# A change to a kernel

A Trainium2 kernel in raw Bass. Each change is traced through the code before it is run; then its result is given, and at the end why.

## The inputs

From the reference program:

~~~python
D_MODEL = 1024
BATCH = 1
SEQ = 1024
DEPTH = 1
HEAD_DIM = 64
N_Q_HEADS = D_MODEL // HEAD_DIM
N_KV_HEADS = N_Q_HEADS // 4
GQA_GROUP = N_Q_HEADS // N_KV_HEADS
ATTN_WIDTH = N_Q_HEADS * HEAD_DIM
KV_WIDTH = N_KV_HEADS * HEAD_DIM
WINDOW = 128
BLOCK = 128
CONV_WIDTH = D_MODEL
CONV_K = 3
D_FF = -(-8 * D_MODEL // (3 * 256)) * 256
SPLIT_SIZES = (ATTN_WIDTH, KV_WIDTH, KV_WIDTH, CONV_WIDTH, CONV_WIDTH, CONV_WIDTH, D_MODEL, D_MODEL)
IN_WIDTH = sum(SPLIT_SIZES)
SPLIT_POINTS = np.cumsum(SPLIT_SIZES)[:-1].tolist()
ALPHA = (2.0 * DEPTH) ** 0.25
BETA = (8.0 * DEPTH) ** -0.25
LN_EPS = 1e-5
NEG_INF = -1e30
kernel_name = "hybrid_shortconv_swa_sink_alibi_deepnorm"
_drawn_inputs = setup_inputs
def setup_inputs(seed: int = 0) -> dict:
    key = jax.random.key(seed)
    ks = jax.random.split(key, 13)
    f32 = jnp.float32
    x = jax.random.normal(ks[0], (BATCH, SEQ, D_MODEL), f32)
    w_in = jax.random.normal(ks[1], (DEPTH, D_MODEL, IN_WIDTH), f32) * D_MODEL ** -0.5
    conv_w = jax.random.normal(ks[2], (DEPTH, CONV_K, CONV_WIDTH), f32) * CONV_K ** -0.5
    attn_sinks = jax.random.normal(ks[3], (DEPTH, N_Q_HEADS), f32) * 0.5
    w_out = jax.random.normal(ks[4], (DEPTH, D_MODEL, D_MODEL), f32) * (D_MODEL ** -0.5 * BETA)
    ln1_g = 1.0 + 0.02 * jax.random.normal(ks[5], (DEPTH, D_MODEL), f32)
    ln1_b = 0.02 * jax.random.normal(ks[6], (DEPTH, D_MODEL), f32)
    w_gate = jax.random.normal(ks[7], (DEPTH, D_MODEL, D_FF), f32) * D_MODEL ** -0.5
    w_up = jax.random.normal(ks[8], (DEPTH, D_MODEL, D_FF), f32) * D_MODEL ** -0.5
    w_down = jax.random.normal(ks[9], (DEPTH, D_FF, D_MODEL), f32) * (D_FF ** -0.5 * BETA)
    ln2_g = 1.0 + 0.02 * jax.random.normal(ks[10], (DEPTH, D_MODEL), f32)
    ln2_b = 0.02 * jax.random.normal(ks[11], (DEPTH, D_MODEL), f32)
    return {"x": x, "w_in": w_in, "conv_w": conv_w, "attn_sinks": attn_sinks, "w_out": w_out,
            "ln1_g": ln1_g, "ln1_b": ln1_b, "w_gate": w_gate, "w_up": w_up, "w_down": w_down,
            "ln2_g": ln2_g, "ln2_b": ln2_b}
def setup_inputs(seed=0):
    import zlib
    import numpy as np
    out = dict(_drawn_inputs(seed))
    spreads = {}
    factors = {'attn_sinks': 7.906, 'ln2_g': 2.923, 'ln2_b': 2.83}
    for name, (base, spread) in spreads.items():
        noise = np.random.default_rng([zlib.crc32(name.encode()), seed]).standard_normal(out[name].shape)
        drawn = base * np.exp(spread * noise) if base else spread * noise
        out[name] = __import__('jax').numpy.asarray(drawn.astype(out[name].dtype))
    for name, factor in factors.items():
        out[name] = (out[name] * factor).astype(out[name].dtype)
    return out
~~~

## The kernel

This version passes the check below. Parts that the changes do not touch are left out, as marked.

~~~python
from contextlib import ExitStack
import numpy as np
import concourse.bass as bass
from concourse import mybir
F32 = mybir.dt.float32
F32R = mybir.dt.float32r
ALU = mybir.AluOpType
ACT = mybir.ActivationFunctionType
AX_X = mybir.AxisListType.X
P = 128
D = 1024
S = 1024
DT = D // P
HALF = 512
HD = 64
NQ, NKV = 16, 4
G = NQ // NKV
NB = S // P
DFF = 2816
FT = DFF // P
NG = FT // 2
# ... lines 22 to 24 left out
SCALE = HD ** -0.5
COL_Q, COL_K, COL_V = 0, D, D + NKV * HD
COL_CB = COL_V + NKV * HD
COL_CC, COL_CH, COL_GC, COL_GA = (COL_CB + D * n for n in (1, 2, 3, 4))
# ... lines 29 to 35 stand in the diff
def conv_table(c):
# ... lines 37 to 75 stand in the diff
    [(unit_end(last_unit(t - 2)) + 0.2, "weight", t) for t in range(2, len(HEAD_TILES))],
# ... lines 77 to 111 stand in the diff
PAIRS = 2 * (NG - 1)
FIRST_HIGH, SECOND_SUM, SECOND_LOW, THIRD_DIFF, FIRST_LOW, FIRST_SUM, FOURTH_DIFF = range(7)
U2, U3, UP0, GATE0, HID0, LOW0, UP1, PART1, SUM1, GATE1, HID1, LOW1 = range(1, 13)
STEPS_OF = 12
SOFT = 4
def turned(n, kb):
    return 0 if n == 0 else 2 * n - 1 + kb
NTURN = 2 * NB - 1
def build(nc, x, w_in, conv_w, sinks, w_out, ln1_g, ln1_b, w_gate, w_up, w_down, ln2_g, ln2_b, out):
    ctx = ExitStack()
    with ctx:
        def sem(name):
            return ctx.enter_context(nc.semaphore(name))
        def sb(stack, name, shape, dt=F32):
            return stack.enter_context(nc.sbuf_tensor(name, shape, dt))
        act_hi = sb(ctx, "act_hi", [P, DT, S], F32R)
        act_lo = sb(ctx, "act_lo", [P, DT, S], F32R)
        res = sb(ctx, "res", [P, DT, S])
# ... lines 130 to 148 left out
        with ExitStack() as st:
            c_sum = sb(st, "c_sum", [P, 2, HALF])
            cu_st = sb(st, "cu_st", [P, 2, HALF])
            cu3 = sb(st, "cu3", [P, HALF])
            ct = sb(st, "ct", [P, 2, HALF])
# ... lines 154 to 156 left out
            vst = sb(st, "vst", [P, NKV, NB * HD])
# ... lines 158 to 160 left out
            for i in (FIRST_SUM, SECOND_SUM, SECOND_LOW, THIRD_DIFF):
                x_form[i] = (sb(st, f"x{i}_hi", [P, 4, HALF], F32R), sb(st, f"x{i}_lo", [P, 4, HALF], F32R))
        with ExitStack() as st:
            tgc = sb(st, "tgc", [P, S])
            sb(st, "to_head", [P, 104])
            pt_hi = sb(st, "pt_hi", [P, 2, G * P], F32R)
            pt_lo = sb(st, "pt_lo", [P, 2, G * P], F32R)
            exps = sb(st, "exps", [P, G * 2 * P + 1])
# ... lines 169 to 175 stand in the diff
            bias = sb(st, "bias", [P, G, 2 * P])
            sc = sb(st, "sc", [P, G, 2 * P + 1])
            sb(st, "to_values", [P, 120])
            vs = sb(st, "vs", [P, NB, 2 * HD], F32R)
# ... lines 180 to 189 left out
        with ExitStack() as st:
            acc = sb(st, "acc", [P, HALF])
            sq_acc = sb(st, "sq_acc", [P, 2, HALF])
# ... lines 193 to 202 left out
        with ExitStack() as st:
            m_hi, m_lo = [], []
            for h in range(2):
                m_hi.append(sb(st, f"m_hi{h}", [P, DT, HALF], F32R))
                m_lo.append(sb(st, f"m_lo{h}", [P, DT, HALF], F32R))
# ... lines 208 to 213 left out
        a3_hi = sb(late, "a3_hi", [P, 4, HALF], F32R)
        a3_lo = sb(late, "a3_lo", [P, 4, HALF], F32R)
# ... lines 216 to 218 left out
        a1_hi = sb(late, "a1_hi", [P, 4, HALF], F32R)
        a1_lo = sb(late, "a1_lo", [P, 4, HALF], F32R)
        a2_hi = sb(late, "a2_hi", [P, 4, HALF], F32R)
        a2_lo = sb(late, "a2_lo", [P, 4, HALF], F32R)
        hid_hi = sb(late, "hid_hi", [P, 2, S], F32R)
# ... lines 224 to 229 stand in the diff
        scores_ps = ps[:, SCORE:SCORE + 2, :].rearrange("p b (g k) -> p (b g) k", k=2 * P)
        x_in = [sem(f"x_in{i}") for i in range(NB)]
        params_in = sem("params_in")
# ... lines 233 to 241 left out
        c_sum_s, c_ph, c_pl, c_prod = sem("conv_w_sum"), sem("conv_w_hi"), sem("conv_w_lo"), sem("conv_product")
        c_s1, c_tanh, c_pair = sem("conv_first_copied"), sem("conv_tanh"), sem("conv_pair_step")
        k_copied, v_copied, v_turned, v_kept = sem("k_copied"), sem("v_copied"), sem("v_turned"), sem("v_kept")
        prep_act, prep_dve = sem("head_prep_act"), sem("head_prep_dve")
        q_hi_s, q_lo_s = sem("q_hi_done"), sem("q_lo_done")
        ga_s, gc_s = sem("ga_tanh_done"), sem("gc_tanh_done")
        conv_s = sem("conv_step")
        scores_s, soft_s, exp_s = sem("scores_done"), sem("softmax_step"), sem("exp_done")
        turn_s, pt_hi_s, pt_lo_s = sem("probs_turned"), sem("pt_hi_done"), sem("pt_lo_done")
        values_s, olo_s, o_s = sem("values_done"), sem("o_lo_copied"), sem("o_step")
# ... lines 252 to 280 left out
        def fp(ap):
            return ap.bitcast(F32)
        def folded(ap):
            return ap.rearrange("p (a b) -> p b a", a=2)
# ... lines 285 to 351 left out
        MEAN, VAR, INV = 6, 7, 5
# ... lines 353 to 362 left out
        def _(sp):
# ... lines 364 to 445 left out
            last = (NG - 2) // 2
# ... lines 447 to 463 left out
        def _(pool):
# ... lines 465 to 480 left out
            def low_part(count, slot):
                pool.wait_ge(w_hi_s, count)
                pool.tensor_tensor(w_lo[:, slot], raw[:, slot], fp(w_hi[:, slot]), ALU.subtract).then_inc(w_lo_s, 1)
# ... lines 484 to 497 left out
            def conv_weights(c):
                def landed(which):
                    pool.wait_ge(c_in[which], 16 * (c + 1))
                def low(j):
# ... lines 502 to 506 left out
                    pool.tensor_tensor(wide(ring(w_lo, n)), src, fp(wide(ring(w_hi, n))),
                                       ALU.subtract).then_inc(c_pl, 1)
# ... lines 509 to 513 left out
                pool.tensor_tensor(c_sum[:, 1], c_sum[:, 0], wide(block_raw(A11)), ALU.subtract).then_inc(c_sum_s, 1)
# ... lines 515 to 517 left out
                pool.tensor_tensor(wide(block_raw(A21)), wide(block_raw(A11)), wide(block_raw(A21)),
                                   ALU.subtract).then_inc(c_sum_s, 1)
# ... lines 520 to 522 left out
                pool.tensor_tensor(c_sum[:, 1], wide(block_raw(A12)), c_sum[:, 1], ALU.subtract).then_inc(c_sum_s, 1)
                low(FIRST_SUM)
                low(FOURTH_DIFF)
                pool.wait_ge(c_pl, 7 * c + 7)
# ... lines 527 to 533 stand in the diff
            def ffn_low_part(s):
                pool.wait_ge(fw_hi_s, s + 1)
                pool.tensor_tensor(ffn_lo(s), ffn_raw(s), fp(ffn_hi(s)), ALU.subtract).then_inc(fw_lo_s, 1)
# ... lines 537 to 553 left out
            def out_low_part(v):
                pool.wait_ge(w_hi_s, IN_TILES + v + 1)
                pool.tensor_tensor(out_lo(v), raw[:, v % 2], fp(out_hi(v)), ALU.subtract).then_inc(w_lo_s, 1)
# ... lines 557 to 657 left out
        def _(act):
# ... lines 659 to 719 left out
            def conv_pair_act(c):
                two = CONV_PAIRS[c][0] == "gc"
                more = c + 1 < NCP
                act.wait_ge(c_prod, 7 * c + 1)
                if c:
                    act.wait_ge(c_pair, conv_step(c - 1, "gate0" if CONV_PAIRS[c - 1][0] == "cc" else "hid0"))
# ... lines 726 to 732 left out
                if two:
                    act.wait_ge(c_prod, 7 * c + FIRST_LOW + 1)
                    act.activation(tokens(ct[:, 0]), bank_of(BX), ACT.Tanh, scale=0.5).then_inc(c_tanh, 1)
# ... lines 736 to 738 left out
                if two:
                    act.wait_ge(c_pair, conv_step(c, "sum1"))
                    act.activation(ct[:, 1], cu_st[:, 1], ACT.Tanh, scale=0.5).then_inc(c_tanh, 1)
                if more:
                    conv_high(c + 1, 3)
            for c in range(NCP):
                conv_pair_act(c)
            def head_weight(t):
                if t == 0:
                    free, count = c_prod, 7 * (NCP - 1) + 5
                elif t == 1:
                    free, count = c_prod, 7 * NCP
                else:
                    free, count = unit_s, 2 * PRO_TILES + last_unit(t - 2) + 1
                high_part(16 * ((PRO_TILES + t) // 2 + 1), t % 2, free, count)
            def head_unit(u):
                tile, h = UNITS[u]
                k, kind, j = HEAD_TILES[tile]
                bank = bank_of(head_bank(u))
                act.wait_ge(unit_s, 2 * PRO_TILES + u + 1)
                if kind == "q":
                    if k:
                        act.wait_ge(scores_s, NB * (k - 1) + 4 * (h + 1))
                    for e in range(2):
                        rows = slice(e * HD, (e + 1) * HD)
                        act.activation(tokens(q_st[rows, 2 * j + e, half(h)]), bank[rows],
                                       ACT.Copy).then_inc(q_hi_s, 1)
                elif kind == "ga":
                    if k:
# ... lines 768 to 775 stand in the diff
                act.wait_ge(soft_s, SOFT * b + 2)
                for g in range(G):
                    if g:
                        act.wait_ge(exp_s, G * b + g)
                    act.activation(prob_and_sink(g, lo), sc[:, g, lo:], ACT.Exp, bias=neg_m[:, g:g + 1], scale=-1.0,
                                   accum_out=rsum[:, g:g + 1]).then_inc(exp_s, 1)
            def keys_high(k):
                if k:
                    act.wait_ge(scores_s, NB * k)
                else:
                    act.wait_ge(k_copied, 4)
                rows = slice((k % 2) * HD, (k % 2 + 1) * HD)
# ... lines 788 to 798 stand in the diff
                for kb in range(1 if n == 0 else 0, 2):
                    act.wait_ge(turn_s, k * NTURN + (turned(n, kb) + 1))
                    act.activation(pt_hi[:, kb], ps[:, TURN + kb, :], ACT.Copy).then_inc(pt_hi_s, 1)
            def values_low(b):
                act.wait_ge(values_s, b + 1)
                if b:
                    act.wait_ge(o_s, 3 * b)
                act.activation(o_lo[:], ps[HD:P, OUT, :], ACT.Copy).then_inc(olo_s, 1)
            def mixer_high(h, m):
                act.activation(m_hi[h][:, m], res[:, m, half(h)], ACT.Copy, scale=0.5).then_inc(m_hi_s, 1)
            def ffn_high_part(s, free, count):
                act.wait_ge(fw_in[s], 16)
                act.wait_ge(free, count)
                act.activation(ffn_hi(s), ffn_raw(s), ACT.Copy).then_inc(fw_hi_s, 1)
            def squares(q, ms=range(DT)):
                for m in ms:
# ... lines 815 to 817 left out
                    elif q and m >= 6:
                        act.wait_ge((even_s, odd_s)[m % 2], 4)
                    elif m >= 2 and 3 * q + (m - 2) // 2:
# ... lines 821 to 823 left out
            def root(q):
                act.wait_ge(stat_s, 3 * q + 2)
                act.activation(std[:], ps[:, VAR, 0:4], ACT.Sqrt, bias=eps[:]).then_inc(std_s, 1)
            def norm_high(q, ms):
                for m in ms:
                    act.wait_ge(norm_s, 8 * q + m + 1)
                    act.activation(act_hi[:, m, half(q)], res[:, m, half(q)], ACT.Identity,
                                   bias=lnb[:, m:m + 1]).then_inc(n_hi_s, 1)
            def out_high_part(v):
# ... lines 833 to 839 stand in the diff
                elif step == "weight":
                    head_weight(n)
                elif step == "out_weight":
                    if n < 2:
                        high_part(16 * ((IN_TILES + n) // 2 + 1), n, unit_s,
                                  2 * PRO_TILES + last_unit(len(HEAD_TILES) - 2 + n) + 1)
                    else:
                        out_high_part(n)
                elif step == "exp":
                    exponents(n)
                elif step == "turn":
                    probs_high(n)
                elif step == "values":
                    values_low(n)
                elif step == "keys":
                    keys_high(n)
                elif step == "value_rows":
                    value_rows_high(n)
                elif step == "mix_first":
                    if n in (0, 6):
                        act.wait_ge(merge_s, 2 * (NKV - 1) + (n == 6))
                    if n == 0:
                        act.wait_ge(prep_dve, 8 * NKV)
                    mixer_high(0, n)
                else:
                    if n == 0:
                        act.wait_ge(scores_s, NKV * NB)
                    if n == 6:
                        act.wait_ge(merge_s, 2 * NKV)
# ... lines 869 to 1012 left out
        def _(dve):
            dve.wait_ge(tables, 9)
            for i in range(16):
# ... lines 1016 to 1021 left out
                dve.tensor_tensor(act_lo[dst], ps[:, 4 + i % 4, :].rearrange("p (c s) -> p c s", c=4),
                                  fp(act_hi[dst]), ALU.subtract).then_inc(x_lo_s, 1)
            def keep_values(i):
# ... lines 1025 to 1027 left out
                for e in range(2):
                    dst = vst[:, 2 * j + e, 4 * HD * h:4 * HD * (h + 1)].rearrange("p (b d) -> p b d", b=4)
                    dve.tensor_copy(dst, src[:, e]).then_inc(v_kept, 1)
            def form(t):
# ... lines 1032 to 1038 left out
                dve.tensor_tensor(one, res[:, t, q1], res[:, t, q0], ALU.subtract).then_inc(xf_s, 1)
                dve.wait_ge(xf_s, 4 * t + 1)
                dve.tensor_tensor(two, res[:, 4 + t, q1], one, ALU.subtract).then_inc(xf_s, 1)
                dve.wait_ge(xf_s, 4 * t + 2)
                dve.tensor_tensor(four, res[:, 4 + t, q0], two, ALU.subtract).then_inc(xf_s, 1)
                dve.tensor_tensor(three, res[:, 4 + t, q1], res[:, t, q1], ALU.subtract).then_inc(xf_s, 1)
                for n, (i, src) in enumerate(((FIRST_SUM, one), (SECOND_SUM, two), (SECOND_LOW, four),
# ... lines 1046 to 1048 left out
                    dve.tensor_tensor(lo[:, t], src, fp(hi[:, t]), ALU.subtract).then_inc(xf_lo_s, 1)
# ... lines 1050 to 1056 left out
            keep_values(3)
            dve.wait_ge(params_in, 16 * 6)
            dve.wait_ge(xf_s, 16)
# ... lines 1060 to 1065 stand in the diff
                    dve.wait_ge(c_pair, conv_step(c, name) - back)
                def taps(h):
                    y = res[:, j, half(h)]
                    done(f"gate{h}")
                    dve.tensor_scalar(y, u_pad[:, h * HALF:(h + 1) * HALF], cw[:, j, 0:1], None,
                                      ALU.mult).then_inc(c_pair, 1)
                    for t in (1, 2):
                        done(f"taps{h}", 3 - t)
                        dve.scalar_tensor_tensor(out=y, in0=u_pad[:, h * HALF + t:(h + 1) * HALF + t],
                                                 scalar=cw[:, j, t:t + 1], in1=y, op0=ALU.mult,
                                                 op1=ALU.add).then_inc(c_pair, 1)
# ... lines 1077 to 1082 left out
                dve.tensor_tensor(u2, u1, y_b, ALU.add).then_inc(c_pair, 1)
                product_done(THIRD_DIFF)
                dve.tensor_tensor(u3t, u1, y_b, ALU.add).then_inc(c_pair, 1)
                done("u3")
# ... lines 1087 to 1093 stand in the diff
                    dve.tensor_tensor(y, y, cu_st[:, 0], ALU.mult).then_inc(c_pair, 1)
                else:
                    product_done(FIRST_LOW)
                    done("up0")
                    dve.tensor_tensor(tokens(u_pad[:, 2:2 + HALF]), u1, x_b, ALU.mult).then_inc(c_pair, 1)
                    taps(0)
                product_done(FIRST_SUM)
                dve.tensor_tensor(u3t, u3t, z_b, ALU.add).then_inc(c_pair, 1)
                dve.tensor_tensor(u2, u2, z_b, ALU.add).then_inc(c_pair, 1)
                product_done(FOURTH_DIFF)
                done("part1")
# ... lines 1105 to 1111 stand in the diff
                    dve.tensor_tensor(y, y, cu3[:], ALU.mult).then_inc(c_pair, 1)
                else:
                    done("sum1")
                    dve.tensor_tensor(u_pad[:, 2 + HALF:2 + S], cu_st[:, 1], cu3[:], ALU.mult).then_inc(c_pair, 1)
                    taps(1)
            for c in range(NCP):
                conv_pair(c)
            dve.wait_ge(c_pair, CONV_STEPS)
            def mixer_low(h, m):
                dve.wait_ge(m_hi_s, DT * h + m + 1)
# ... lines 1122 to 1128 stand in the diff
                                      ALU.subtract).then_inc(prep_dve, 1)
            def bias_of(k):
                if k:
                    dve.wait_ge(soft_s, SOFT * NB * k)
                for g in range(G):
                    slope = float(np.float32(2.0 ** (-8.0 * (G * k + g + 1) / NQ)))
                    dve.scalar_tensor_tensor(out=bias[:, g], in0=negdist[:], scalar=slope, in1=mask[:],
                                             op0=ALU.mult, op1=ALU.add).then_inc(prep_dve, 1)
# ... lines 1137 to 1145 stand in the diff
                bank, cols, n = bank_of(head_bank(u)), half(h), kind_count(u)
                if kind == "q":
                    for e in range(2):
                        rows, other = slice(e * HD, (e + 1) * HD), slice((1 - e) * HD, (2 - e) * HD)
                        dve.wait_ge(q_hi_s, 2 * n)
                        dve.tensor_tensor(tokens(q_st[other, 2 * j + e, cols]), bank[rows],
                                          tokens(fp(q_st[rows, 2 * j + e, cols])), ALU.subtract).then_inc(q_lo_s, 1)
                elif kind == "gc":
                    y = res[:, 2 * k + 1, cols]
                    dve.wait_ge(gc_s, n)
                    dve.scalar_tensor_tensor(out=y, in0=tgc[:, cols], scalar=1.0, in1=y, op0=ALU.add,
                                             op1=ALU.mult).then_inc(conv_s, 1)
# ... lines 1158 to 1171 stand in the diff
                                         in1=bias[:, :, lo:], op0=ALU.mult, op1=ALU.subtract).then_inc(soft_s, 1)
                soft_done(b, 1)
                dve.tensor_reduce(neg_m[:], sc[:, :, lo:], AX_X, ALU.min).then_inc(soft_s, 1)
# ... lines 1175 to 1182 left out
            def probs_low(b):
                k, n = b // NB, b % NB
                for kb in range(1 if n == 0 else 0, 2):
                    dve.wait_ge(pt_hi_s, k * NTURN + (turned(n, kb) + 1))
                    dve.tensor_tensor(pt_lo[:, kb], ps[:, TURN + kb, :], fp(pt_hi[:, kb]),
                                      ALU.subtract).then_inc(pt_lo_s, 1)
            def gate_attention(b):
# ... lines 1190 to 1195 left out
                for e in range(2):
                    dve.tensor_tensor(o_sum[e * HD:(e + 1) * HD], o_ps[:, e], lo[:, e], ALU.add).then_inc(o_s, 1)
# ... lines 1198 to 1201 left out
            def x_sum(h, m):
                dve.wait_ge(m_lo_s, DT * h + m + 1)
                dve.tensor_tensor(res[:, m, half(h)], fp(act_hi[:, m, half(h)]), fp(act_lo[:, m, half(h)]),
                                  ALU.add).then_inc(xsum_s, 1)
# ... lines 1206 to 1222 left out
            def norm_low(q, m):
                dve.wait_ge(n_hi_s, 8 * q + m + 1)
                dve.scalar_tensor_tensor(out=act_lo[:, m, half(q)], in0=res[:, m, half(q)], scalar=lnb[:, m:m + 1],
                                         in1=fp(act_hi[:, m, half(q)]), op0=ALU.add,
                                         op1=ALU.subtract).then_inc(n_lo_s, 1)
# ... lines 1228 to 1246 left out
            for step, n in DVE_STEPS:
                if step == "unit":
                    head_unit(n)
                elif step == "scores":
                    softmax(n)
                elif step == "exp":
                    normalise(n)
                elif step == "turn":
                    probs_low(n)
                elif step == "values":
                    gate_attention(n)
                elif step == "keys":
                    keys_low(n)
                elif step == "bias":
                    bias_of(n)
                elif step == "value_rows":
                    value_rows_low(n)
                elif step == "mix_first":
# ... lines 1265 to 1279 stand in the diff
                if v == DT + 3:
                    invert(0)
                if v == DT + 4:
                    normalise_half(0, range(4))
                if v == DT + 5:
                    normalise_half(0, range(4, DT), 6, lambda: out_sum(OUT_TILES - 2))
# ... lines 1286 to 1294 left out
            def hidden_low(h, t):
                dve.wait_ge(silu_s, 4 * h + 2 * t + 2)
                dve.scalar_tensor_tensor(out=hid_lo[:, t, half(h)], in0=u_st[:, t], scalar=0.5,
                                         in1=fp(hid_hi[:, t, half(h)]), op0=ALU.mult,
                                         op1=ALU.subtract).then_inc(hid_s, 1)
# ... lines 1300 to 1302 left out
            def token_sums(t):
                if t:
                    dve.wait_ge(alo_s, 2 * t)
                dve.tensor_tensor(u3[:], res[:, t, half(1)], res[:, t, half(0)], ALU.subtract).then_inc(asum_s, 1)
                dve.wait_ge(asum_s, 3 * t + 1)
                dve.scalar_tensor_tensor(out=w_sum[:, 0], in0=res[:, 4 + t, half(1)], scalar=lnb[:, 4 + t:5 + t],
                                         in1=u3[:], op0=ALU.add, op1=ALU.subtract).then_inc(asum_s, 1)
# ... lines 1310 to 1312 left out
                dve.scalar_tensor_tensor(out=fourth[:, t * HALF:(t + 1) * HALF], in0=res[:, 4 + t, half(0)],
                                         scalar=lnb[:, 4 + t:5 + t], in1=w_sum[:, 0], op0=ALU.add,
                                         op1=ALU.subtract).then_inc(asum_s, 1)
            def token_lows(t):
                dve.wait_ge(ahi_s, 2 * t + 1)
                dve.tensor_tensor(a1_lo[:, t], u3[:], fp(a1_hi[:, t]), ALU.subtract).then_inc(alo_s, 1)
                dve.wait_ge(ahi_s, 2 * t + 2)
                dve.tensor_tensor(a2_lo[:, t], w_sum[:, 0], fp(a2_hi[:, t]), ALU.subtract).then_inc(alo_s, 1)
# ... lines 1321 to 1373 left out
            def pair(i, c, down=None):
# ... lines 1375 to 1423 left out
            last = (NG - 2) // 2
# ... lines 1425 to 1474 left out
        def _(pe):
            def low_last(bank, w_h, w_l, a_hi, a_lo, tiles, ready, low):
# ... lines 1477 to 1481 left out
                for t in range(tiles):
                    last = pe.matmul(bank, w_l(t), folded(a_hi(t)), start=False, stop=(t == tiles - 1))
                return last
            def product(bank, w_h, w_l, a_hi, a_lo, tiles, ready=None):
                for t in range(tiles):
# ... lines 1487 to 1491 left out
                    last = pe.matmul(bank, w_l(t), hi, start=False, stop=(t == tiles - 1))
# ... lines 1493 to 1500 left out
            def turn_x(i):
# ... lines 1502 to 1505 left out
                for c in range(4):
                    last = pe.transpose(ps[:, 4 + i % 4, blk(c)], xs[:, st, blk(4 * cg + c)], ident[:])
                last.then_inc(x_turned, 1)
            def turn_v(i):
# ... lines 1510 to 1512 left out
                for b in range(4):
                    last = pe.transpose(ps[:, 3 + i % 2, blk(b)], u_pad[:, 2 + (i % 2) * HALF + b * P:2 + (i % 2) * HALF + (b + 1) * P],
# ... lines 1515 to 1556 left out
            def conv_product(c, j):
                n = 7 * c + j
                pe.wait_ge(c_pl, n + 1)
                if j == FIRST_HIGH:
                    if c:
                        pe.wait_ge(c_pair, conv_step(c - 1, "gate0"))
                    else:
                        pe.wait_ge(k_copied, 2)
                elif j == SECOND_SUM:
                    if c:
                        pe.wait_ge(c_pair, conv_step(c - 1, "sum1"))
# ... lines 1568 to 1570 left out
                elif j == SECOND_LOW and c == 0:
                    pe.wait_ge(v_kept, 8)
                elif j == FIRST_SUM and c == 0:
                    pe.wait_ge(k_copied, 4)
                elif j == THIRD_DIFF:
                    pe.wait_ge(c_pair, conv_step(c, "u2"))
                elif j == FIRST_LOW:
                    pe.wait_ge(c_s1, c + 1)
                elif j == FOURTH_DIFF:
                    pe.wait_ge(c_pair, conv_step(c, "u3"))
                bank = {FIRST_HIGH: BX, SECOND_SUM: BY, SECOND_LOW: BW, THIRD_DIFF: BY, FIRST_LOW: BX, FIRST_SUM: BZ,
                        FOURTH_DIFF: BY}[j]
                out, on = ps[:, bank, :], j in (THIRD_DIFF, FIRST_LOW)
                for t in range(4):
                    hi, lo = ring(w_hi, n)[:, t], ring(w_lo, n)[:, t]
                    b_hi, b_lo = (folded(ap) for ap in x_right(j, t))
                    pe.matmul(out, hi, b_hi, start=(t == 0 and not on), stop=False, skip_group_check=True)
                    pe.matmul(out, hi, b_lo, start=False, stop=False, skip_group_check=True)
                    last = pe.matmul(out, lo, b_hi, start=False, stop=(t == 3), skip_group_check=True)
                last.then_inc(c_prod, 1)
            for c in range(NCP):
                for j in range(7):
                    conv_product(c, j)
# ... lines 1594 to 1600 stand in the diff
                if b:
                    pe.wait_ge(soft_s, SOFT * (b - 1) + 1)
                keys = slice(max(n - 1, 0) * P, (n + 1) * P)
                for g in range(G):
                    dst = scores_ps[:, g, (P if n == 0 else 0):]
                    pe.matmul(dst, q_st[:, g, blk(n)], ks_hi[:, keys], start=True, stop=False)
                    last = pe.matmul(dst, q_st[:, g, blk(n)], ks_lo[:, keys], start=False, stop=True)
                last.then_inc(scores_s, 1)
            def turn_probs(b):
# ... lines 1610 to 1613 left out
                for kb in range(1 if n == 0 else 0, 2):
                    for g in range(G):
                        last = pe.transpose(ps[:, TURN + kb, blk(g)], prob[:, g, blk(kb)], ident[:])
                    last.then_inc(turn_s, 1)
            def values(b):
# ... lines 1619 to 1631 stand in the diff
            attend = {"scores": scores, "turn": turn_probs, "values": values}
            def attention_in(first):
                return {at - first: (lambda step=step, b=b: attend[step](b)) for at, step, b in PE_STEPS
                        if first <= at < first + 8}
            for u, (tile, h) in enumerate(UNITS):
                if u == 0:
                    pe.wait_ge(c_pair, conv_step(NCP - 1, "gate0"))
                elif u == 1:
                    pe.wait_ge(c_pair, conv_step(NCP - 1, "sum1"))
                elif u >= 3:
                    pe.wait_ge(*consumed(u - 3))
                slot, hook = tile % 2, weave(attention_in(unit_end(u - 1)))
                count = PRO_TILES + tile + 1
                if h == 0:
                    pe.wait_ge(w_hi_s, count)
                    low_last(ps[:, head_bank(u), :], lambda t: w_hi[:, slot, t], lambda t: w_lo[:, slot, t],
                             lambda t: act_hi[:, t, half(0)], lambda t: act_lo[:, t, half(0)], DT, hook,
                             lambda: pe.wait_ge(w_lo_s, count)).then_inc(unit_s, 1)
                else:
                    project(slot, h, head_bank(u), hook).then_inc(unit_s, 1)
            def mean(q):
                pe.wait_ge(acc_s, 7 * (q + 1))
                pe.matmul(ps[:, MEAN, :], mean_of[:], acc[:], start=True, stop=True).then_inc(stat_s, 1)
            def variance(q):
                pe.wait_ge(even_s, 3 * (q + 1))
                pe.wait_ge(odd_s, 3 * (q + 1))
                for b in range(4):
                    for part in range(2):
                        last = pe.matmul(ps[:, VAR, b:b + 1], sq_acc[:, part, blk(b)], mean_of[:, 0:1],
                                         start=(part == 0), stop=(part == 1))
                last.then_inc(stat_s, 1)
            def spread(q):
                pe.wait_ge(inv_s, q + 1)
                for b in range(4):
                    last = pe.matmul(ps[:, INV, blk(b)], inv[:, b:b + 1].broadcast_to([P, P]), ident[:],
                                     start=True, stop=True)
                last.then_inc(stat_s, 1)
            def project_out(h, v, at={}):
                if v >= OB:
                    pe.wait_ge(res_s, v - OB + 1)
                elif v < 3:
                    pe.wait_ge(*consumed(len(UNITS) - 3 + v))
# ... lines 1674 to 1720 left out
            def pair_product(i, c, j):
# ... lines 1722 to 1738 left out
                for t in range(4):
# ... lines 1740 to 1743 left out
                    last = pe.matmul(out, lo, b_hi, start=False, stop=(t == 3), skip_group_check=True)
# ... lines 1745 to 1763 left out
            def last_rows(i):
# ... lines 1765 to 1772 left out
                for b in range(2):
# ... lines 1774 to 1777 left out
                    for t in range(2):
# ... lines 1779 to 1781 left out
                        last = pe.matmul(bank, hid_lo[:, t, blk(i)], w_h, start=False, stop=(t == 1))
# ... lines 1783 to 1799 left out
~~~

## The check

Each version is built for the chip and then run in the instruction-level simulator with its race detector on. The run must end, and the outputs must be finite and agree with the reference within bounds. A version can fail by a data race, a semaphore race, a deadlock, NaN or inf, wrong values, a read of memory that it has not written, or a refusal by the build. The simulator fills memory that was never written with NaN and refuses most reads of bytes that still belong to an earlier tile. The race detector takes semaphore waits and drains, with what follows from them, as order. Queue order serves between TensorE's matmuls and transposes, except in the row-tile case below; on another engine it does not order a compute instruction's write after an earlier compute instruction's read, whatever the distance. It also counts as data races, when nothing orders them, two engines on one PSUM bank and 32-partition quadrant, reads included; two matmuls from different row tiles of one tiling mode into one bank and quadrant; and two Pool instructions in which different Q7 cores both read or both write the same 16 partitions, the cores being counted from each operand's start partition. A wait on an engine's compute instruction covers its earlier compute instructions. Most reads of SBUF or PSUM bytes last written under another tensor's name are refused, padding included.

## Change 1, to the kernel above

~~~diff
--- before.py
+++ after.py
@@ -29,7 +29,10 @@
 PRO_TILES = 4
 PRO_UNITS = [(0, 0), (1, 0), (0, 1), (1, 1), (2, 0), (2, 1), (3, 0), (3, 1)]
 COLS = {"q": COL_Q, "ga": COL_GA, "cc": COL_CC, "ch": COL_CH, "cb": COL_CB, "gc": COL_GC}
-CONV_PAIRS = [pair for k in range(NKV) for pair in (("cc", "ch", 2 * k), ("gc", "cb", 2 * k), ("cc", "ch", 2 * k + 1))]
+PLAIN = (0, 1, 2, 3)
+CONV_PAIRS = []
+for _j in range(DT):
+    CONV_PAIRS += [("cc", "ch", _j)] + ([("gc", "cb", _j)] if _j % 2 == 0 or _j // 2 not in PLAIN else [])
 NCP = len(CONV_PAIRS)
 CONV_A = {"u2": 1, "u3": 2, "up0": 3, "gate0": 4, "taps0": 7, "up1": 8, "part1": 9, "sum1": 10, "gate1": 11, "taps1": 14}
 CONV_B = {"u2": 1, "u3": 2, "up0": 3, "gate0": 4, "hid0": 5, "up1": 6, "part1": 7, "sum1": 8, "gate1": 9, "hid1": 10}
@@ -37,39 +40,44 @@
     return CONV_A if CONV_PAIRS[c][0] == "cc" else CONV_B
 def conv_step(c, name):
     return sum(max(conv_table(b).values()) for b in range(c)) + conv_table(c)[name]
-CONV_STEPS = conv_step(NCP - 1, "taps1")
+CONV_STEPS = conv_step(NCP - 1, "taps1" if CONV_PAIRS[-1][0] == "cc" else "hid1")
 HEAD_TILES = [(0, "q", 0), (0, "q", 1)]
 for _k in range(NKV):
-    HEAD_TILES += [(_k, "ga", 0), (_k, "ga", 1), (_k, "gc", 1), (_k, "cb", 1)]
+    HEAD_TILES += [(_k, "ga", 0), (_k, "ga", 1)] + ([(_k, "gc", 1), (_k, "cb", 1)] if _k in PLAIN else [])
     if _k < NKV - 1:
         HEAD_TILES += [(_k + 1, "q", 0), (_k + 1, "q", 1)]
 IN_TILES = PRO_TILES + len(HEAD_TILES)
 OUT_TILES = 2 * DT
 UNITS = [(0, 0), (0, 1), (1, 0), (1, 1)]
 for _k in range(NKV):
-    _i = 2 + 6 * _k
-    UNITS += [(_i, 0), (_i + 1, 0), (_i, 1), (_i + 1, 1), (_i + 2, 0), (_i + 2, 1), (_i + 3, 0), (_i + 3, 1)]
+    _i = HEAD_TILES.index((_k, "ga", 0))
+    UNITS += [(_i, 0), (_i + 1, 0), (_i, 1), (_i + 1, 1)]
+    if _k in PLAIN:
+        UNITS += [(_i + 2, 0), (_i + 2, 1), (_i + 3, 0), (_i + 3, 1)]
+        _i += 2
     if _k < NKV - 1:
-        UNITS += [(_i + 4, 0), (_i + 5, 0), (_i + 4, 1), (_i + 5, 1)]
+        UNITS += [(_i + 2, 0), (_i + 3, 0), (_i + 2, 1), (_i + 3, 1)]
 PRE = 4
-TURN_OF = 96
+STEP = [12 if _k in PLAIN else 8 for _k in range(NKV)]
+TURN_AT = [sum(8 * n for n in STEP[:_k]) for _k in range(NKV)]
 def kind_count(u):
     return sum(HEAD_TILES[t][1] == HEAD_TILES[UNITS[u][0]][1] for t, _ in UNITS[:u + 1])
 def last_unit(tile):
     return max(u for u, (t, _) in enumerate(UNITS) if t == tile)
 def unit_end(u):
     return 8 * (u + 1 - PRE)
-def block_at(b, later):
-    return TURN_OF * (b // NB) + 12 * (b % NB) + later
-LAST_TURN = TURN_OF * (NKV - 1)
+def block_at(b, later, later_of_short=None):
+    k = b // NB
+    return TURN_AT[k] + STEP[k] * (b % NB) + (later if STEP[k] == 12 else later_of_short or later)
+LAST_TURN = TURN_AT[NKV - 1]
 OUT_FROM = LAST_TURN + 64
 def out_end(v):
     return OUT_FROM + 8 * (v + 1)
 def scheduled(*groups):
     return [(step, n) for _, step, n in sorted((at, step, n) for group in groups for at, step, n in group)]
 BLOCKS = range(NKV * NB)
-PE_STEPS = sorted([(block_at(b, 0), "scores", b) for b in BLOCKS] + [(block_at(b, 14), "turn", b) for b in BLOCKS]
-                  + [(block_at(b, 20), "values", b) for b in BLOCKS])
+PE_STEPS = sorted([(block_at(b, 0), "scores", b) for b in BLOCKS] + [(block_at(b, 14, 11), "turn", b) for b in BLOCKS]
+                  + [(block_at(b, 20, 15), "values", b) for b in BLOCKS])
 ACT_STEPS = scheduled(
     [(unit_end(u) + 0.1, "unit", u) for u in range(len(UNITS)) if HEAD_TILES[UNITS[u][0]][1] != "cb"],
     [(-40, "weight", 0), (-33, "weight", 1)],
@@ -77,35 +85,40 @@
     [(unit_end(last_unit(len(HEAD_TILES) - 2 + v)) + 0.2, "out_weight", v) for v in range(2)],
     [(out_end(v - 2) + 0.2, "out_weight", v) for v in range(2, DT)],
     [(block_at(b, 4.3), "exp", b) for b in BLOCKS],
-    [(block_at(b, 15.2), "turn", b) for b in BLOCKS],
-    [(block_at(b, 21.2), "values", b) for b in BLOCKS],
-    [(-30 if k == 0 else TURN_OF * k - 10.5, "keys", k) for k in range(NKV)],
-    [(-29 if k == 0 else TURN_OF * k + 9.5, "value_rows", k) for k in range(NKV)],
+    [(block_at(b, 15.2, 12.1), "turn", b) for b in BLOCKS],
+    [(block_at(b, 21.2, 16.1), "values", b) for b in BLOCKS],
+    [(-30 if k == 0 else block_at(NB * k - 1, 1.5), "keys", k) for k in range(NKV)],
+    [(-31 if k == 0 else TURN_AT[k] - 30.1, "value_rows", k) for k in range(NKV)],
     [(LAST_TURN + 14 + 4 * m, "mix_first", m) for m in range(6)],
     [(LAST_TURN + 63.8, "mix_first", m) for m in (6, 7)],
-    [(LAST_TURN + 94 + 1.3 * m, "mix_second", m) for m in range(6)],
+    [(LAST_TURN + 99.5 + 0.1 * m, "mix_second", m) for m in range(4)],
+    [(LAST_TURN + 105.4 + 0.1 * m, "mix_second", m) for m in (4, 5)],
     [(LAST_TURN + 112.4 + 0.1 * (m - 6), "mix_second", m) for m in (6, 7)])
 DVE_STEPS = scheduled(
     [(unit_end(u) + (0.2 if HEAD_TILES[UNITS[u][0]][1] == "cb" else 0.9), "unit", u) for u in range(len(UNITS))
      if HEAD_TILES[UNITS[u][0]][1] != "ga"],
     [(block_at(b, 1), "scores", b) for b in BLOCKS],
-    [(block_at(b, 8.2), "exp", b) for b in BLOCKS],
-    [(block_at(b, 16.2), "turn", b) for b in BLOCKS],
-    [(block_at(b, 22.2), "values", b) for b in BLOCKS],
-    [(-28 if k == 0 else TURN_OF * k - 7.5, "keys", k) for k in range(NKV)],
-    [(-27 if k == 0 else TURN_OF * k - 3.5, "bias", k) for k in range(NKV)],
-    [(-26 if k == 0 else TURN_OF * k + 10.2, "value_rows", k) for k in range(NKV)],
+    [(block_at(b, 8.2, 7.5), "exp", b) for b in BLOCKS],
+    [(block_at(b, 16.2, 13), "turn", b) for b in BLOCKS],
+    [(block_at(b, 22.2, 17.2), "values", b) for b in BLOCKS],
+    [(-28 if k == 0 else block_at(NB * k - 1, 4.5), "keys", k) for k in range(NKV)],
+    [(-27 if k == 0 else block_at(NB * k - 1, 8.5, 7.7), "bias", k) for k in range(NKV)],
+    [(-29 if k == 0 else TURN_AT[k] - 29.2, "value_rows", k) for k in range(NKV)],
     [(LAST_TURN + 14.8 + 4 * m, "mix_first", m) for m in range(6)],
     [(LAST_TURN + 64.6, "mix_first", m) for m in (6, 7)],
+    [(LAST_TURN + 25.5 + 6 * m, "x_first", m) for m in range(6)],
+    [(LAST_TURN + 114.5 + 0.1 * m, "x_first", m) for m in (6, 7)],
     [(out_end(v) + 0.3, "out_sum", v) for v in range(DT)],
-    [(LAST_TURN + 95 + 1.3 * m, "mix_second", m) for m in range(6)],
-    [(LAST_TURN + 113.2 + 0.1 * (m - 6), "mix_second", m) for m in (6, 7)])
+    [(LAST_TURN + 101 + 0.1 * m, "mix_second", m) for m in range(2)],
+    [(LAST_TURN + 107 + 0.1 * m, "mix_second", m) for m in range(2, 6)],
+    [(LAST_TURN + 113.2 + 0.1 * (m - 6), "mix_second", m) for m in (6, 7)],
+    [(LAST_TURN + 115 + 1.6 * m, "x_second", m) for m in range(DT)])
 POOL_STEPS = scheduled(
     [(-39, "weight", 0), (-32, "weight", 1)],
     [(unit_end(last_unit(t - 2)) + 1.5, "weight", t) for t in range(2, len(HEAD_TILES))],
     [(unit_end(last_unit(len(HEAD_TILES) - 2 + v)) + 1.5, "out_weight", v) for v in range(2)],
-    [(TURN_OF * k + 61, "merge_first", k) for k in range(NKV)],
-    [(TURN_OF * k + 110, "merge_second", k) for k in range(NKV)],
+    [(block_at(NB * k + 3, 25, 20), "merge_first", k) for k in range(NKV)],
+    [(block_at(NB * k + 7, 25.5, 20.5), "merge_second", k) for k in range(NKV)],
     [(out_end(v - 2) + 1.5, "out_weight", v) for v in range(2, DT)],
     [(out_end(m) + 2, "channel_sum", m) for m in range(6)])
 WARM = [14, 6, 8, 2, 0]
@@ -169,7 +182,8 @@
             o_lo = sb(st, "o_lo", [HD, G * P])
             sb(st, "to_keys_too", [P, 120])
             sb(st, "under_keys", [P, 2 * S + NKV * NB * HD])
-            sb(st, "under_m_lo", [P, DT, HALF])
+            vs_even = sb(st, "vs_even", [P, NB, 2 * HD], F32R)
+            sb(st, "under_m_lo", [P, DT * HALF - NB * 2 * HD])
             q_st = sb(st, "q_st", [P, G, S], F32R)
             ks_hi = sb(st, "ks_hi", [P, S], F32R)
             ks_lo = sb(st, "ks_lo", [P, S], F32R)
@@ -224,6 +238,8 @@
         hid_lo = sb(late, "hid_lo", [P, 2, S], F32R)
         ps = ctx.enter_context(nc.psum_tensor("ps", [P, 8, HALF], F32))
         SCORE, TURN, OUT = 3, 5, 7
+        def value_rows(k):
+            return vs if k % 2 else vs_even
         prob = exps[:, 0:G * 2 * P].rearrange("p (g k) -> p g k", g=G)
         def prob_and_sink(g, lo):
             return exps[:, g * 2 * P + lo:(g + 1) * 2 * P + 1]
@@ -527,7 +543,8 @@
             for c in range(NCP):
                 conv_weights(c)
             def merge(k, h):
-                pool.wait_ge(conv_s, 4 * k + 3 + h)
+                if k in PLAIN:
+                    pool.wait_ge(conv_s, 4 * PLAIN.index(k) + 3 + h)
                 pool.wait_ge(o_s, k * (3 * NB) + (3 * NB // 2) * (h + 1))
                 both = res[:, 2 * k:2 * k + 2, half(h)]
                 pool.tensor_tensor(both, both, tga[:, :, half(h)], ALU.add).then_inc(merge_s, 1)
@@ -768,8 +785,8 @@
                         act.wait_ge(merge_s, 2 * (k - 1) + h + 1)
                     act.activation(tokens(tga[:, j, half(h)]), bank, ACT.Tanh, scale=0.5).then_inc(ga_s, 1)
                 else:
-                    if k:
-                        act.wait_ge(conv_s, 4 * (k - 1) + h + 1)
+                    if PLAIN.index(k):
+                        act.wait_ge(conv_s, 4 * (PLAIN.index(k) - 1) + h + 1)
                     act.activation(tokens(tgc[:, half(h)]), bank, ACT.Tanh, scale=0.5).then_inc(gc_s, 1)
             def exponents(b):
                 lo = P if b % NB == 0 else 0
@@ -788,11 +805,11 @@
                 for to in range(2):
                     act.activation(ks_hi[to * HD:(to + 1) * HD], kst[rows, k // 2], ACT.Copy).then_inc(prep_act, 1)
             def value_rows_high(k):
-                if k:
-                    act.wait_ge(values_s, NB * k)
-                else:
-                    act.wait_ge(v_kept, 8)
-                act.activation(vs[:, :, 0:HD], vst[:, k].rearrange("p (b d) -> p b d", b=NB),
+                if k == 0:
+                    act.wait_ge(c_prod, 7 * NCP)
+                if k > 1:
+                    act.wait_ge(values_s, NB * (k - 1))
+                act.activation(value_rows(k)[:, :, 0:HD], vst[:, k].rearrange("p (b d) -> p b d", b=NB),
                                ACT.Copy).then_inc(prep_act, 1)
             def probs_high(b):
                 k, n = b // NB, b % NB
@@ -833,7 +850,6 @@
                 act.wait_ge(w_in_s[v % 2], 16 * ((IN_TILES + v) // 2 + 1))
                 act.wait_ge(out_s, out_slot_free(v))
                 act.activation(out_hi(v), raw[:, v % 2], ACT.Copy).then_inc(w_hi_s, 1)
-            act.wait_ge(c_pair, CONV_STEPS)
             for step, n in ACT_STEPS:
                 if step == "unit":
                     head_unit(n)
@@ -1060,6 +1076,7 @@
             dve.wait_ge(xf_lo_s, 16)
             def conv_pair(c):
                 two, j = CONV_PAIRS[c][0] == "gc", CONV_PAIRS[c][2]
+                gates = sum(pair[0] == "gc" for pair in CONV_PAIRS[:c])
                 def product_done(i):
                     dve.wait_ge(c_prod, 7 * c + i + 1)
                 def done(name, back=0):
@@ -1087,7 +1104,7 @@
                 dve.tensor_tensor(u1, u3t, w_b, ALU.add).then_inc(c_pair, 1)
                 if two:
                     y = res[:, j, half(0)]
-                    dve.wait_ge(c_tanh, 2 * (c // 3) + 1)
+                    dve.wait_ge(c_tanh, 2 * gates + 1)
                     dve.scalar_tensor_tensor(out=y, in0=ct[:, 0], scalar=1.0, in1=y, op0=ALU.add,
                                              op1=ALU.mult).then_inc(c_pair, 1)
                     done("gate0")
@@ -1105,7 +1122,7 @@
                 dve.tensor_tensor(u2, u2, y_b, ALU.add).then_inc(c_pair, 1)
                 if two:
                     y = res[:, j, half(1)]
-                    dve.wait_ge(c_tanh, 2 * (c // 3) + 2)
+                    dve.wait_ge(c_tanh, 2 * gates + 2)
                     dve.scalar_tensor_tensor(out=y, in0=ct[:, 1], scalar=1.0, in1=y, op0=ALU.add,
                                              op1=ALU.mult).then_inc(c_pair, 1)
                     done("gate1")
@@ -1122,7 +1139,7 @@
                 dve.scalar_tensor_tensor(out=m_lo[h][:, m], in0=res[:, m, half(h)], scalar=0.5,
                                          in1=fp(m_hi[h][:, m]), op0=ALU.mult, op1=ALU.subtract).then_inc(m_lo_s, 1)
             def keys_low(k):
-                dve.wait_ge(prep_act, 3 * k + 2)
+                dve.wait_ge(prep_act, 3 * k + 3)
                 rows = slice((k % 2) * HD, (k % 2 + 1) * HD)
                 for to in range(2):
                     dve.tensor_tensor(ks_lo[to * HD:(to + 1) * HD], kst[rows, k // 2], fp(ks_hi[rows]),
@@ -1137,9 +1154,9 @@
                 dve.tensor_scalar(sc[:, :, 2 * P:], snk[:, G * k:G * (k + 1)].rearrange("p (g o) -> p g o", o=1), -1.0,
                                   None, ALU.mult).then_inc(prep_dve, 1)
             def value_rows_low(k):
-                dve.wait_ge(prep_act, 3 * k + 3)
-                dve.tensor_tensor(vs[:, :, HD:2 * HD], vst[:, k].rearrange("p (b d) -> p b d", b=NB),
-                                  fp(vs[:, :, 0:HD]), ALU.subtract).then_inc(prep_dve, 1)
+                dve.wait_ge(prep_act, 3 * k + 1)
+                dve.tensor_tensor(value_rows(k)[:, :, HD:2 * HD], vst[:, k].rearrange("p (b d) -> p b d", b=NB),
+                                  fp(value_rows(k)[:, :, 0:HD]), ALU.subtract).then_inc(prep_dve, 1)
             def head_unit(u):
                 tile, h = UNITS[u]
                 k, kind, j = HEAD_TILES[tile]
@@ -1158,14 +1175,14 @@
                 else:
                     y = tokens(res[:, 2 * k + 1, cols])
                     dve.wait_ge(unit_s, 2 * PRO_TILES + u + 1)
-                    dve.wait_ge(conv_s, 4 * k + h + 1)
+                    dve.wait_ge(conv_s, 4 * PLAIN.index(k) + h + 1)
                     dve.tensor_tensor(y, bank, y, ALU.mult).then_inc(conv_s, 1)
             def soft_done(b, step):
                 dve.wait_ge(soft_s, SOFT * b + step)
             def softmax(b):
                 lo = P if b % NB == 0 else 0
                 dve.wait_ge(scores_s, b + 1)
-                dve.wait_ge(prep_dve, 8 * (b // NB) + 7)
+                dve.wait_ge(prep_dve, 8 * (b // NB) + 8)
                 if b:
                     soft_done(b, 0)
                 dve.scalar_tensor_tensor(out=sc[:, :, lo:2 * P], in0=scores_ps[:, :, lo:], scalar=-SCALE,
@@ -1265,15 +1282,15 @@
                     mixer_low(0, n)
                 elif step == "mix_second":
                     mixer_low(1, n)
-                else:
+                elif step == "x_first":
                     x_sum(0, n)
+                elif step == "x_second":
+                    x_sum(1, n)
+                else:
                     out_sum(n)
             for v in range(DT, OUT_TILES):
                 if v != OUT_TILES - 2:
-                    x_sum(1, v - DT)
                     out_sum(v)
-                if v == OUT_TILES - 3:
-                    x_sum(1, DT - 2)
                 if v == DT + 1:
                     dve.wait_ge(res_s, DT)
                     centre(0)
@@ -1594,7 +1611,7 @@
             def scores(b):
                 k, n = b // NB, b % NB
                 if n == 0:
-                    pe.wait_ge(prep_dve, 8 * k + 2)
+                    pe.wait_ge(prep_dve, 8 * k + 3)
                     pe.wait_ge(q_lo_s, 8 * k + (4 if k else 8))
                 if n == 4:
                     pe.wait_ge(q_lo_s, 8 * k + 8)
@@ -1619,13 +1636,13 @@
                 k, n = b // NB, b % NB
                 pe.wait_ge(pt_lo_s, k * NTURN + (turned(n, 1) + 1))
                 if n == 0:
-                    pe.wait_ge(prep_dve, 8 * k + 8)
+                    pe.wait_ge(prep_dve, 8 * k + 1)
                 if b:
                     pe.wait_ge(o_s, 3 * (b - 1) + 2)
                 kbs = [1] if n == 0 else [0, 1]
                 for kb in kbs:
                     for part in (pt_hi, pt_lo):
-                        last = pe.matmul(ps[:, OUT, :], vs[:, n - 1 + kb, :], folded(part[:, kb]),
+                        last = pe.matmul(ps[:, OUT, :], value_rows(k)[:, n - 1 + kb, :], folded(part[:, kb]),
                                          start=(kb == kbs[0] and part is pt_hi),
                                          stop=(kb == 1 and part is pt_lo))
                 last.then_inc(values_s, 1)
~~~

### Trace

1. The hunks in order.
- Tables: `PLAIN`, `CONV_PAIRS`, `CONV_STEPS`, `HEAD_TILES`, `UNITS`, `STEP`, `TURN_AT` and `block_at` are rewritten.
- Schedules: `value_rows` moves earlier, `mix_second` moves, `x_first`/`x_second` are new, and `merge_second` moves by half a unit.
- SBUF: `vs_even` is cut from the pad `under_m_lo`; `value_rows(k)` selects `vs_even` or `vs`.
- Pool: the `conv_s` wait in `merge` is indexed by `PLAIN`.
- ACT: `tgc` wait re-indexed; new waits in `value_rows_high`; the initial `act.wait_ge(c_pair, CONV_STEPS)` is removed.
- DVE: `gates` replaces `c // 3`; `prep_act`/`prep_dve` thresholds change; `x_sum` calls move into the schedule.
- PE: the `prep_dve` thresholds in `scores` and `values` change.

2. Do the generated tables still match the rest? With `PLAIN = (0,1,2,3)`, j=0 gives cc0, gc0; j=1 gives cc1; j=6 gives cc6, gc6; j=7 gives cc7. That is the old list, NCP=12, ending in "cc", so `CONV_STEPS` uses `taps1` as before. `HEAD_TILES.index((k,"ga",0))` is 2, 8, 14, 20, which is 2+6k. After `_i += 2`, the next q tiles are old `_i+4`, `_i+5`. `TURN_AT` is 0, 96, 192, 288, and every STEP is 12, so the third argument of `block_at` is never used. `gates` is 0 at c=1, 1 at c=4, 3 at c=10: equal to `c // 3`. `PLAIN.index(k)` is k.

3. Which schedule entries really move? Keys on ACT: `block_at(8k-1, 1.5)` = 96k-10.5, unchanged. DVE keys 96k-7.5 and bias 96k-3.5 are unchanged. `merge_first` is 96k+61. `merge_second` becomes 96k+109.5; in the last turn Pool's neighbours sit at 105.5/106 and 113.5/114, in the earlier turns farther away, so its order is kept. The moves left are the value rows, the mixer steps and the x sums.

4. `prep_act` counts. ACT now runs value_rows(0) at -31 and keys(0) at -30, giving 1 then 3. For k=2 it runs at 161.9 and 181.5, giving 7 then 9. For k=3: 10, then 12. `value_rows_low` waits 3k+1 (1, 7, 10) and `keys_low` waits 3k+3 (3, 9, 12). Both are exact.

5. `prep_dve` counts. DVE runs rows (1), keys (2), bias (4+1). k=0 gives 1, 3, 8; k=3 gives 25, 27, 32. `scores` waits 8k+3, `values` 8k+1, `softmax` 8k+8, and each names the intended producer. `mix_first` 0 waits 32, still all of them.

6. Is `vs_even` safe on first write? Its 8*128*4 = 4096 bytes come out of the pad; 4096-1024 = 3072 elements remain, so later offsets do not move. From the names, `under_keys` covers key and value staging, and the bytes after it were the conv phase's `x_form` (lines 158 to 160 are left out). PE reads those until the last product, and `act.wait_ge(c_prod, 7 * NCP)` = 84 precedes the write. DVE's low half waits `prep_act` 1, so it inherits this order. Every column of `vs_even` is written, 0:64 by ACT and 64:128 by DVE, before PE's `prep_dve` 1.

7. The `v_kept` wait disappeared. Is `vst` complete? `conv_product` for c=0, SECOND_LOW has `pe.wait_ge(v_kept, 8)`, and c_prod 84 follows from it on the PE queue. The read is ordered.

8. Reuse of the two row buffers. k=2 overwrites `vs_even` after values_s 8, the end of k=0. k=3 overwrites `vs` after values_s 16, the end of k=1. For k=1 no wait is written, but `vs` has had no values reader yet and ACT has already passed c_prod 84, which clears the old conv operands. No deadlock arises: values(7) stands at 104 on PE, while ACT needs it at 161.9.

9. Does `m_lo[0]` overwrite `vs_even` too early? The pad's name says that it lies under `m_lo`; the exact base is among omitted lines. The last even reader is values(23) at 192+84+20 = 296. ACT's `values_low(23)` at 297.2 waits values_s 24, and `mixer_high(0,0)` comes at 302. DVE's `mixer_low(0,0)` waits m_hi_s 1. That wait covers ACT's earlier work, so the PE reads are done.

10. What did the removed `c_pair` wait protect? Before softmax feedback, ACT runs weights 0 to 3, value rows, keys and units 0 to 3.
- Weights 0 and 1 keep c_prod 82 and 84, which free the rings; PE had waited c_pl, so Pool's reads are done; weights 2 and 3 wait unit_s 10 and 12.
- `ks_hi` and `q_st` fall after c_prod 84. The last conv pair on DVE then touches `u_pad`, `cu_st`, `cu3` and `res`, whose places are before the keys as far as printed.
- `k_copied` 4 still guards `kst`.
- Could ACT read a bank that DVE still reads? PE unit 0 waits gate0 and unit 1 waits sum1; ACT waits unit_s 9 and up. Sum1 is DVE's last PSUM read of the pair.
- `exps`, `tgc` and `pt_hi` come later. exponents(0) at 4.3 waits soft_s 2, which DVE raises only after `dve.wait_ge(c_pair, CONV_STEPS)`; unit 4 is at 8.1. This closes the early-overwrite question for them.

11. Mixer second half. ACT m=0..3 at LAST+99.5 first wait scores_s 32, so `q_st` and the keys are dead. exponents(31) at +88.3 waited soft_s 126, so DVE's bias reads are done; DVE's `m_lo[1]` writes wait m_hi_s. m=0..5 read rows merged by merge_s 6, and m=6 waits 8. DVE's m=0,1 at 101 and 2..5 at 107 stay in counting order and behind their ACT halves.

12. Does an early `x_sum` overwrite mixer input? x_first m is at 25.5+6m and mix_first at 14.8+4m: 25.5 after 14.8, and 55.5 after 34.8. Rows 6 and 7 go from 64.6 to 114.5. `x_sum` waits m_lo_s m+1, and that chain includes ACT's read through m_hi_s. x_second waits 9..16, all incremented by 113.3, before 115. xsum_s still rises in the order (0,0..7), (1,0..7). out_sum(0) at 72.3, out_sum(6) at 120.3 and out_sum(7) at 128.3 follow their sums. The body of `out_sum` is left out; earlier x sums only meet a threshold sooner.

13. Can the moved sums deadlock? x_first 6 depends on DVE's own mixer_low 6. mix_second 6 needs merge_s 8, hence o_s 96 from gate_attention(31) at +106.2, earlier on DVE than +113.2. Pool's channel_sum(4) at +106 needs out_sum(4) at +104.3. No cycle appears.

14. Weighing: counts, buffer alternation and mixer order all close. The riskiest access is ACT's first write of `vs_even` with the `c_pair` wait gone; `act.wait_ge(c_prod, 7 * NCP)` closes it. The remaining doubt is the unseen layout. The forecast is a pass.

Verdict before the run: it passes the check (chance of passing: 87 in 100).

### Result

The version failed with a data race.

~~~text
RaceCondition: Single-core race (core 0)
READ(res) without proper synchronization with prior op WRITE(res) which is DVE instruction #602, but this READ is only synchronized with DVE instructions through #601.
Prior Instruction I-4404 : DVE TensorTensor wait:S[m_lo_done]>=7 out=[dt.float32@res_set+6144:[[8192, 128], [1, 512]]] in=[dt.float32@act_hi_set+6144:[[8192, 128], [1, 512]], dt.float32@act_lo_set+6144:[[8192, 128], [1, 512]]] op=AluOpType.add  update:S[x_sum_done]++1
Current Instruction I-4415 : DVE TensorScalarPtr wait:S[x_sum_done]>=7 out=[dt.float32@res_set+6144:[[8192, 128], [1, 512]]] in=[dt.float32@res_set+6144:[[8192, 128], [1, 512]], 1.189207115002721, dt.float32@ps_set+1024:[[4096, 128], [1, 2], [2, 256]]] op0=AluOpType.mult reverse0=False op1=AluOpType.add reverse1=False apply_transpose=False is_tensor_scalar_addr=False is_scalar_tensor_tensor=True is_tensor_tensor_scan=False negate_second_output=False  update:S[res_tile_done]++1
~~~

## Trying a fix

The message pairs the write of `x_sum(0, 6)` (DVE #602, `res` offset 6144 = row 6, half 0, waiting `m_lo_done` 7) with the read in `out_sum(6)`, which waits `x_sum_done` 7 and is thereby ordered only through #601. The new line `[(LAST_TURN + 114.5 + 0.1 * m, "x_first", m) for m in (6, 7)]` adds 0.6 and 0.7, so the steps stand at +115.1 and +115.2, not from +114.5. `x_second` 0 stands at +115.0 and goes first. After six first-half sums it makes the seventh increment, and `x_sum(0, 6)` makes only the eighth. Step 12 took the counting order as kept. Placing both first-half sums before `x_second` 0 repairs it; subtracting 6, as the neighbouring `mix_second` entries do, keeps the intended times. The other printed offsets without that subtraction change no order.

~~~diff
--- before.py
+++ after.py
@@ -108,5 +108,5 @@
     [(LAST_TURN + 64.6, "mix_first", m) for m in (6, 7)],
     [(LAST_TURN + 25.5 + 6 * m, "x_first", m) for m in range(6)],
-    [(LAST_TURN + 114.5 + 0.1 * m, "x_first", m) for m in (6, 7)],
+    [(LAST_TURN + 114.5 + 0.1 * (m - 6), "x_first", m) for m in (6, 7)],
     [(out_end(v) + 0.3, "out_sum", v) for v in range(DT)],
     [(LAST_TURN + 101 + 0.1 * m, "mix_second", m) for m in range(2)],
~~~

The two sums move to +114.5 and +114.6, after `mix_second` 7 at +113.3 and before `x_second` 0 at +115.0. The increments then follow rows 0 to 7 of the first half and rows 0 to 7 of the second, so counts 7 and 8 name the rows read. No count total or SBUF size changes, and `m_lo_s` 7 and 8 are long reached, so no deadlock arises. The remaining risk is a later fault in left-out layout or waits that this race hid. Chance of passing: 88 in 100.

The patched version passed the check.

The run confirms that the reordered list passes the check; the patched version was not run on a chip. The patch cures the fault: `x_sum(0, 6)` makes the seventh increment again. It gives up nothing of the change, since the early second-half sums stay, and it adds no wait. The forecast's count 8 for row 7 is a guess: the body of `out_sum` is left out, and the message shows only the wait for 7.

## Why change 1 failed

The rule is in the Trainium skill's Vector engine page: DVE program order does not make a read after a write safe. The page measured that one intervening DVE op removes the stale read; here `x_first` 7 and `x_second` 1 to 3 lie between, so likely only the checker objects. Before the change the branch ran `x_sum(0, n)` directly before `out_sum(n)`, and second-half sums followed the schedule.

The trace in hindsight. Step 12 was wrong: "Rows 6 and 7 go from 64.6 to 114.5" and "xsum_s still rises in the order (0,0..7), (1,0..7)". It took the offset `0.1 * m` as starting at zero, although the neighbouring `mix_second` entry, with `0.1 * (m - 6)`, showed the contrast.

Step 12 also said that earlier x sums only meet a threshold sooner. That is the harm itself: a sum of another tile can fill the count.

Step 14 repeated the error by closing the mixer order and naming `vs_even` as the riskiest access. The positions in steps 3, 4, 9 and 13 recount correctly.

To carry over. When steps that increment one semaphore are moved into a list sorted by computed positions, evaluate every position at the first and last index and number the increments in sorted order. Each waiter's count must still reach the increment of its own producer, or of a later compute instruction on the producer's engine, also on one DVE queue, unless a drain or another wait already orders the two.
